# A change to a kernel

A Trainium2 kernel in raw Bass. Each change is traced through the code before it is run; then its result is given, and at the end why.

## The inputs

From the reference program:

~~~python
D_MODEL = 1024
BATCH = 1
SEQ = 2048
DEPTH = 1
DEC_BATCH = 8
DEC_SEQ = 1
PAST_LEN = 16384
PAGE_SIZE = 128
ML_HEADS = 4
ML_DK = D_MODEL // 8
ML_DV = D_MODEL // 8
ML_WIDTH = ML_HEADS * ML_DV
ML_QK_WIDTH = ML_HEADS * ML_DK
ML_CHUNK = 128
CM_HEADS = 4
CM_HEAD_DIM = D_MODEL // 8
CM_WIDTH = CM_HEADS * CM_HEAD_DIM
CM_CHUNK = 128
MIX_WIDTH = ML_WIDTH + CM_WIDTH
IN_SIZES = (ML_QK_WIDTH, ML_QK_WIDTH, ML_WIDTH, ML_WIDTH, ML_HEADS, ML_HEADS, CM_WIDTH, CM_WIDTH)
N_IN = sum(IN_SIZES)
D_FF = -(-8 * D_MODEL // (3 * 256)) * 256
N_MOD = 6
EPS = 1e-6
kernel_name = "hybrid_mlstm_chunkmlp_decode_step"
_drawn_inputs = setup_inputs
def setup_inputs(seed: int = 0) -> dict:
    key = jax.random.key(seed)
    ks = jax.random.split(key, 24)
    f = jnp.float32
    nrm = lambda k_, s: jax.random.normal(k_, s, f)
    inp = {}
    inp['x_prompt'] = nrm(ks[0], (BATCH, SEQ, D_MODEL))
    inp['x_sample'] = nrm(ks[1], (DEC_BATCH, DEC_SEQ, D_MODEL))
    inp['c_prompt'] = nrm(ks[2], (BATCH, D_MODEL))
    inp['c_sample'] = nrm(ks[3], (DEC_BATCH, D_MODEL))
    inp['state_mlstm_C'] = 0.5 * nrm(ks[4], (DEPTH, DEC_BATCH, ML_HEADS, ML_DV, ML_DK))
    inp['state_mlstm_n'] = 0.5 * nrm(ks[5], (DEPTH, DEC_BATCH, ML_HEADS, ML_DK))
    inp['state_mlstm_m'] = nrm(ks[6], (DEPTH, DEC_BATCH, ML_HEADS))
    inp['w_ada'] = nrm(ks[7], (DEPTH, D_MODEL, N_MOD * D_MODEL)) * D_MODEL ** -0.5
    inp['b_ada'] = 0.02 * nrm(ks[8], (DEPTH, N_MOD * D_MODEL))
    inp['g_norm1'] = 1.0 + 0.05 * nrm(ks[9], (DEPTH, D_MODEL))
    inp['w_in'] = nrm(ks[10], (DEPTH, D_MODEL, N_IN)) * D_MODEL ** -0.5
    f_bias = jnp.broadcast_to(jnp.linspace(3.0, 6.0, ML_HEADS, dtype=f), (DEPTH, ML_HEADS))
    i_bias = 0.1 * nrm(ks[11], (DEPTH, ML_HEADS))
    inp['b_gate'] = jnp.concatenate([i_bias, f_bias + 0.05 * nrm(ks[12], (DEPTH, ML_HEADS))], axis=-1)
    inp['g_mlstm_head'] = 1.0 + 0.05 * nrm(ks[13], (DEPTH, ML_HEADS, ML_DV))
    inp['ln_v_g'] = 1.0 + 0.05 * nrm(ks[14], (DEPTH, CM_HEADS, CM_HEAD_DIM))
    inp['ln_v_b'] = 0.02 * nrm(ks[15], (DEPTH, CM_HEADS, CM_HEAD_DIM))
    inp['w_s'] = nrm(ks[16], (DEPTH, CM_HEADS, CM_CHUNK, CM_CHUNK)) * CM_CHUNK ** -0.5
    inp['b_s'] = 1.0 + 0.1 * nrm(ks[17], (DEPTH, CM_HEADS, CM_CHUNK))
    inp['w_out'] = nrm(ks[18], (DEPTH, MIX_WIDTH, D_MODEL)) * MIX_WIDTH ** -0.5
    inp['g_norm2'] = 1.0 + 0.05 * nrm(ks[19], (DEPTH, D_MODEL))
    inp['w_gate_up'] = nrm(ks[20], (DEPTH, D_MODEL, 2 * D_FF)) * D_MODEL ** -0.5
    inp['w_down'] = nrm(ks[21], (DEPTH, D_FF, D_MODEL)) * D_FF ** -0.5
    inp['g_final'] = 1.0 + 0.05 * nrm(ks[22], (D_MODEL,))
    return inp
def setup_inputs(seed=0):
    import zlib
    import numpy as np
    out = dict(_drawn_inputs(seed))
    spreads = {}
    factors = {'g_mlstm_head': 4.37, 'ln_v_b': 2.856}
    for name, (base, spread) in spreads.items():
        noise = np.random.default_rng([zlib.crc32(name.encode()), seed]).standard_normal(out[name].shape)
        drawn = base * np.exp(spread * noise) if base else spread * noise
        out[name] = __import__('jax').numpy.asarray(drawn.astype(out[name].dtype))
    for name, factor in factors.items():
        out[name] = (out[name] * factor).astype(out[name].dtype)
    return out
~~~

## The kernel

This version passes the check below. Parts that the changes do not touch are left out, as marked.

~~~python
from contextlib import ExitStack
import concourse.bass as bass
from concourse import mybir
F32 = mybir.dt.float32
F32R = mybir.dt.float32r
BF16 = mybir.dt.bfloat16
ALU = mybir.AluOpType
ACT = mybir.ActivationFunctionType
AX = mybir.AxisListType
P = 128
D = 1024
KT = D // P
SEQ = 2048
BLK = 512
NBLK = SEQ // BLK
TT = BLK // P
# ... lines 17 to 23 left out
DFF = 2816
FT = DFF // P
# ... lines 26 to 37 left out
S_DOWN = S_UP + 2 * FT
OUT_Q = KT // 2
DOWN_Q = FT // 2
N_DOWN = 2 * DOWN_Q
QM = FT // 2
HB = BLK // 2
PIECES = ((0, 4), (4, 8), (8, QM))
SEVEN_K = ((0, 2), (2, 4), (4, 6), (6, 8), (8, 9), (9, QM))
# ... lines 46 to 55 stand in the diff
       20, "CMS", "CU0", 21, "CU1", "ML", 22, "CU2", 23, "CU3"]
SAMPLES = {2: ("SG", "SV"), 3: ("SW",), 4: ("SD",), 6: ("SC",), 7: ("C0", "C1"), 8: ("C2", "C3"),
# ... lines 58 to 61 left out
N_ADA = NMOD * D // BLK
# ... lines 63 to 65 left out
N_TH_IN = 7
# ... lines 67 to 70 left out
    def __init__(self, sem, per=0, before=0):
        self.sem, self.per, self.before = sem, per, before
    def at(self, blk, n):
        return blk * self.per + (self.before + n)
def hybrid_step(nc, x_prompt, x_sample, c_prompt, c_sample, state_C, state_n, state_m, w_ada, b_ada,
# ... lines 76 to 79 left out
    with ctx:
        base = 16896
        def place(name, shape, dt, at):
            return nc.alloc_sbuf_tensor_at(name, shape, dt, offset=base + at)
# ... lines 84 to 95 left out
        xn = place("xn", [P, KT, TT, P], F32, HL)
# ... lines 97 to 99 left out
        x_sb, X = new("x_sb", [P, TT, D], F32)
        x1, X1 = new("x1", [P, TT, D], F32)
        work, WK = new("work", [P, 4, BLK], F32)
# ... lines 103 to 105 left out
        raw2, _ = new("raw2", [P, KT, P], F32)
        kb = 1024
# ... lines 108 to 122 left out
        quad = place("quad", [P, QM, 4, HB], F32, U)
        part = place("part", [P, QM, 4, HB], F32R, U + 44 * kb)
# ... lines 125 to 135 stand in the diff
        vg = place("vg", [P, H, PN], F32, X1 + 4 * kb)
        k_tm = place("k_tm", [P, H, P], F32, X1 + 6 * kb + 128)
        col = place("col", [P, TT, P], F32, X1 + 8 * kb + 128)
        RT = place("RT", [P, BLK], F32, X1 + 10 * kb + 128)
        R1 = place("R1", [P, BLK], F32, X1 + 12 * kb + 128)
        CN, _ = new("CN", [P, H, PN], F32)
# ... lines 142 to 151 left out
        ident, _ = new("ident", [P, P], F32)
# ... lines 153 to 169 left out
        WD, _ = new("WD", [P, TT, H], F32)
        dd, _ = new("dd", [P, 4, H], F32)
        SS, _ = new("SS", [P, TT, H], F32)
# ... lines 173 to 175 left out
        MV, _ = new("MV", [P, TT, H, 2], F32)
# ... lines 177 to 229 left out
        for n, w in (("g", 8), ("pg", 8), ("bg", 8), ("nA", 4), ("e", 4), ("l", 4), ("lf", 4), ("mi", 4), ("m", 4),
                     ("m0", 4), ("em", 4), ("qk", 4), ("nq", 4), ("den", 4), ("den2", 4), ("quant", 16),
# ... lines 232 to 236 left out
        assert base + top[0] <= 229344, top[0]
        gt1 = place("gt1", [P, D], F32, U)
# ... lines 239 to 245 stand in the diff
        T = bank[2:4]
        SP_, EP_, N1, N2 = bank[4:8]
        def two_banks(first, step):
            return banks[:, first:first + step + 1:step, 0:2 * PN].rearrange("p b (h e) -> p b h e", e=PN)
        PV, QC, KV = two_banks(4, 2), two_banks(5, 2), two_banks(2, 1)
        s_gu = N1[:, 0:FT * 2 * NB].rearrange("p (i u b) -> p i u b", u=2, b=NB)
# ... lines 252 to 254 left out
        NT_BANK = [SP_, EP_, N1, N2]
        FIRST_NORM_BANK = [EP_, G[0], SP_, N1, N2, T[0], G[1], T[1]]
        UP_NORM_BANK = [G[0], SP_, EP_, N1, N2, T[0], T[1], G[1]]
        OUT_BANK = [G[0], T[0], T[1], G[1]]
        DOWN_BANK = [T[0], T[1], G[0], G[1]]
        SEVEN_BANK = {P1: T, P2: T, P5: G, P6: (N1, N2), P7: T, P3: G, P4: T}
        sems = {}
        def sem(name):
            if name not in sems:
                sems[name] = ctx.enter_context(nc.semaphore(name))
            return sems[name]
# ... lines 266 to 285 left out
        def signal(name, per, before=0):
            return Signal(sem(name), per, before)
        raw_in = [signal(f"raw_in{i}", 16 * (S_DOWN // 2 + 1)) for i in range(2)]
        sev_in = [signal(f"sev_in{i}", 16 * (NSEV // 3 - (i < 2))) for i in range(3)]
# ... lines 290 to 296 stand in the diff
        lo_done = signal("lo_done", NSLAB)
        slab_used = signal("slab_used", NSLAB, 1)
        evac = signal("evac", N_WIN + FT, 1)
        silu_done = signal("silu_done", FT, 1)
        gated = signal("gated", FT, 1)
        act_hi_done = signal("act_hi_done", FT)
        act_ready = signal("act_ready", FT)
        tile_ps = signal("tile_ps", 2 * (TT - 1))
# ... lines 305 to 311 stand in the diff
        ms = signal("ms", TT + 2, 1)
# ... lines 313 to 318 left out
        h32 = signal("h32", 2 * KT, KT)
        h_ready = signal("h_ready", 2 * KT, KT + 2)
# ... lines 321 to 364 left out
        def sev_product(n):
            prod, w = divmod(n, len(SEVEN_K))
            return prod, SEVEN_K[w], w == 0, w == len(SEVEN_K) - 1
        def sev_end(prod):
            return S_DOWN + len(SEVEN_K) * (prod + 1)
# ... lines 370 to 382 stand in the diff
        ada_v = w_ada[0].rearrange("(k p) n -> p k n", p=P)
# ... lines 384 to 388 left out
        down_v = w_down[0].rearrange("(k p) n -> p k n", p=P)
# ... lines 390 to 409 left out
        def _(sp):
            sp.dma_start(xs[0:NB, :], c_sample).then_inc(sem("c_in"), 16)
            sp.dma_start(xs[NB:R, :], c_prompt).then_inc(sem("cp_in"), 16)
            sp.dma_start(mod0[:, :], b_ada[:, 0:N_ADA0 * BLK].broadcast_to([R, N_ADA0 * BLK]))\
# ... lines 414 to 416 left out
            def load(blk, s, src, nk):
                if blk is not None:
                    sp.wait_ge(lo_done.sem, lo_done.at(blk, s - 1))
                sp.dma_start(raw[:, s % 2, 0:nk, :], src).then_inc(raw_in[s % 2].sem, 16)
# ... lines 421 to 427 stand in the diff
                if n < 2:
                    sp.wait_ge(lo_done.sem, lo_done.at(blk, S_DOWN + n - 1))
                    done = raw_in[n]
                else:
# ... lines 432 to 442 stand in the diff
                sp.dma_start(pairs(raw, s % 2), view[:, 2 * q:2 * q + 2, j * BLK:(j + 1) * BLK])\
                    .then_inc(raw_in[s % 2].sem, 16)
            def gate_row(done, dst, n, c0, c1):
                sp.dma_start(dst, gate_rows[n:n + 1, c0:c1].broadcast_to([P, c1 - c0])).then_inc(done.sem, 16)
            load_in(None, 0)
            load_in(None, 1)
            def sample_loads(s):
                if s == 3:
                    sp.wait_ge(sem("proj_out"), 16 * N_TH_IN)
                    for dst, src in ((proj[:, 0:GATE0], proj_rows[:, 0:GATE0]), (proj[:, GATE0:], proj_rows[:, U0:]),
                                     (sm["pg"][:, :], proj_rows[:, GATE0:U0])):
                        sp.dma_start(dst, src).then_inc(sem("proj_in"), 16)
                    for dst, src, single in ((sm["bg"][:, :], b_gate.broadcast_to([NB, 2 * H]), False),
# ... lines 456 to 459 left out
                        sp.dma_start(dst, src, allow_slow_non_contiguous=single).then_inc(sem("state_in"), 16)
                if s == 6:
                    sp.wait_ge(*once("vo_ps"))
                    for i, src in enumerate((ln_g, ln_b)):
                        sp.dma_start(lnrow[:, i, :], src.rearrange("o h e -> o (h e)").broadcast_to([NB, HW]))                            .then_inc(sem("srow_in"), 16)
# ... lines 465 to 473 left out
            def window_loads(blk, last=False):
                for s in range(2, N_WIN):
# ... lines 476 to 481 left out
                    if s == MAX_ROWS_AT + 1:
                        sp.wait_ge(max_out.sem, max_out.at(blk, 16))
                        for c in range(TT):
                            sp.dma_start(decay[:, c], max_rows[:, c * P:(c + 1) * P].unsqueeze(0)
                                         .broadcast_to([P, H, P])).then_inc(decay_in.sem, 16)
            def sp_block(blk):
                window_loads(blk)
                for n in range(N_OUT):
                    j, q = divmod(n, OUT_Q)
                    load_pair(blk, S_OUT + n, out_v, q, j)
                    if n == 0:
# ... lines 493 to 513 stand in the diff
                    sp.dma_start(raw[:, s, :, :], in_v[:, :, c:c + P]).then_inc(raw_in[s].sem, 16)
            def sp_last(blk):
# ... lines 516 to 524 left out
                for n in range(N_OUT):
                    j, q = divmod(n, OUT_Q)
                    load_pair(S_OUT + n, out_v, q, j)
                    if n == 0:
                        sp.wait_ge(sem("gates_out"), 64)
                        sp.wait_ge(b_done.sem, b_done.at(blk, TT))
                        gate_row(gt1_in, gt1[:, :], 0, 0, D)
                        sp.wait_ge(out_read.sem, out_read.at(blk, 0))
# ... lines 533 to 538 left out
                for n in range(N_DOWN):
                    j, q = divmod(n, DOWN_Q)
                    load_pair(S_DOWN + n, down_v, q, j)
                    if n == DOWN_Q + 4:
                        sp.wait_ge(out_read.sem, out_read.at(blk, 3 * TT))
# ... lines 544 to 548 left out
            for i in range(TT):
                sp.wait_ge(sem("y_row"), i + 1)
                sp.wait_ge(y_left.sem, y_left.at(NBLK - 1, i + 1))
                sp.dma_start(y_last[:, i, :], x1[:, i, :]).then_inc(sem("y_rows_out"), 16)
            sp.wait_ge(sem("y_rows_out"), 16 * TT)
        @block.gpsimd
        def _(pool):
            pool.memset(half[:, :], -0.5).then_inc(sem("z_ident"), 1)
            pool.memset(ident[:, :], 0.0).then_inc(sem("z_ident"), 1)
# ... lines 558 to 567 left out
            def power(done, out, src, width, rows):
                pool.tensor_tensor(out, src, half[0:rows, 0:width], ALU.pow).then_inc(done, 1)
# ... lines 570 to 572 left out
            def root(blk, n):
                pool.wait_ge(ms.sem, ms.at(blk, MEANS[n]))
                power(rs.sem, rrt[:, :], msq[:, :], TT, P)
            def tile_root(blk, i):
                pool.wait_ge(ms.sem, ms.at(blk, i + 1))
                t = i % TT
                power(rs.sem, rrt[:, t:t + 1], msq[:, t:t + 1], 1, P)
            pool.sem_inc(x1_free.sem, 1)
# ... lines 581 to 587 left out
            for m, ts in ((0, (4, 5)), (1, (10, 11))):
                for t in ts:
                    pool.wait_ge(thin_ev.sem, thin_ev.at(0, t + 1))
                    pool.dma_start(gate_rows[m:m + 1, t % 2 * BLK:(t % 2 + 1) * BLK], mod_rows(t)[NB:R, :])\
                        .then_inc(sem("gates_out"), 16)
# ... lines 593 to 610 left out
            def samples_mixing():
# ... lines 612 to 624 left out
                pool.tensor_tensor(by_head(lnrow[:, 0, :]), by_head(q8), each_head(sm["bs0"][:, :]), ALU.add).then_inc(done, 1)
# ... lines 626 to 676 stand in the diff
                    samples_state()
# ... lines 678 to 708 left out
                    state_out()
# ... lines 710 to 724 stand in the diff
                        pool.tensor_tensor(x1[:, i, 0:BLK], x1[:, i, 0:BLK], g_fin[:, 0:BLK], ALU.mult)\
# ... lines 726 to 731 left out
                else:
# ... lines 733 to 737 left out
                    pool.sem_inc(x1_free.sem, 1)
# ... lines 739 to 754 left out
        def _(act):
            def fetch(name, dst, src, single=False):
                act.dma_start(dst, src, allow_slow_non_contiguous=single).then_inc(sem(name), 16)
# ... lines 758 to 768 left out
            def squares(blk, n, x_tiles, c0=0, c1=D, part=0, rows=range(TT)):
                if n >= 0:
                    act.wait_ge(ms.sem, ms.at(blk, MEANS[n - 1]))
                before = {-1: -TT, 0: 0, 1: 2 * TT, 2: 3 * TT}[n] + part * TT
                for i in rows:
                    if n >= 0 or i > 0:
                        act.wait_ge(squared.sem, squared.at(blk, before + i))
                    act.activation((up_junk if n == 0 else junk)[:, c0:c1], x_tiles[:, i, c0:c1], ACT.Square,
                                   accum_out=ssum[:, part, i:i + 1]).then_inc(squared.sem, 1)
# ... lines 778 to 781 left out
            def load_ada(t):
                act.wait_ge(thin_used.sem, max(t - 1, N_ADA0))
                act.dma_start(thin_stage(t), ada_v[:, :, t * BLK:(t + 1) * BLK]).then_inc(thin_in[t % 4].sem, 16)
                if t >= N_ADA0 + 4:
                    act.wait_ge(sem("modT_ps"), t - 6)
                    act.wait_ge(sem("gates_out"), 32)
# ... lines 788 to 842 left out
            def split_hi_seven(blk, n):
                (m0, m1), (src, dst, _) = sev_product(n)[1], sev_slot(n)
# ... lines 845 to 851 stand in the diff
                act.wait_ge(raw_in[s].sem, raw_in[s].at(blk, 16 * (S_DOWN // 2 + 2)))
                act.wait_ge(slab_used.sem, slab_used.at(blk, NSLAB - 2 + s))
                act.activation(w_hi[:, s], raw[:, s], ACT.Copy).then_inc(hi_done.sem, 1)
            def first_product_out(blk):
                act.wait_ge(gated.sem, gated.at(blk, FT))
                for i in range(2):
                    if i == 0:
                        act.wait_ge(prod_ps.sem, prod_ps.at(blk, 1))
                    else:
                        act.wait_ge(slab_used.sem, slab_used.at(blk, sev_end(P1)))
                    act.activation(work[:, 2 + i], SEVEN_BANK[P1][i], ACT.Copy).then_inc(u_set.sem, 1)
# ... lines 863 to 869 stand in the diff
            def scale_right(blk, rows):
                act.wait_ge(rs.sem, rs.at(blk, MEANS[1]))
                for i in rows:
                    act.activation(xn[:, KT // 2:KT, i, :],
                                   x_sb[:, i, BLK:D].rearrange("p (k e) -> p k e", e=P), ACT.Copy,
                                   scale=rrt[:, i:i + 1]).then_inc(right_scaled.sem, 1)
# ... lines 876 to 882 stand in the diff
            def mix_slab(blk, s):
# ... lines 884 to 921 left out
            def act_block(blk, last, first=False):
                for step in PRE + MIX:
                    if isinstance(step, int):
                        if first and step == N_WIN // 2:
                            act.wait_ge(sem("gates_out"), 64)
# ... lines 927 to 1014 left out
                for n in range(0 if last else NSEV):
# ... lines 1016 to 1021 left out
                    prod, w = divmod(n, len(SEVEN_K))
# ... lines 1023 to 1077 left out
        def _(ve):
# ... lines 1079 to 1081 left out
            def link(ins):
                at["n"] += 1
                ins.then_inc(chain.sem, 1)
                if at["blk"] is None:
                    ve.wait_ge(chain.sem, at["n"])
                else:
                    ve.wait_ge(chain.sem, chain.at(at["blk"], at["n"]))
# ... lines 1089 to 1155 left out
            def thin_in_rows(t):
# ... lines 1157 to 1160 left out
                row = thin_rows(t)[:, 0:n]
# ... lines 1162 to 1171 left out
            def middle_columns():
                ve.wait_ge(sem("modT_ps"), 7)
                ps = turned(SP_, 2, 5)
# ... lines 1175 to 1405 left out
            def vs_center(blk):
                v = vs_tm[:, :, :, :].rearrange("p c h e -> p (c h) e")
                mean = MV[:, :, :, 0].rearrange("p c h -> p (c h)")
                ve.tensor_tensor(v, v, each_head(mean), ALU.subtract).then_inc(lnv_done.sem, 1)
# ... lines 1410 to 1439 left out
            def out_tiles(blk, j):
# ... lines 1441 to 1444 left out
                for i in range(TT):
                    tile_ready(blk, 0, j, i, S_OUT + (j + 1) * OUT_Q)
                    link(ve.tensor_tensor(x1[:, i, cols], OUT_BANK[i][:, :], gt1[:, cols], ALU.mult))
                    ve.sem_inc(out_read.sem, 1)
                    ve.tensor_tensor(x1[:, i, cols], x1[:, i, cols], x_sb[:, i, cols], ALU.add)\
                        .then_inc(zadd.sem, 1)
# ... lines 1451 to 1454 left out
            def down_tiles(blk, j, ending=False):
                cols = slice(j * BLK, (j + 1) * BLK)
                ve.wait_ge(gt2_in.sem, gt2_in.at(blk, 16 * (j + 1)))
                if ending:
                    ve.wait_ge(sem("s_read"), N_OUT + 2 * FT + N_DOWN)
                    ve.tensor_copy(s_ev[:, :], SP_[:, :]).then_inc(sem("s_evict"), 1)
                    left_mean(blk, 3 * TT)
                for i in range(TT):
                    tile_ready(blk, 1, j, i, S_DOWN + (j + 1) * DOWN_Q)
                    ve.wait_ge(zadd.sem, zadd.at(blk, (2 + j) * TT + i))
                    link(ve.tensor_tensor(work[:, 0], DOWN_BANK[i][:, :], work[:, 1], ALU.mult))
                    ve.sem_inc(out_read.sem, 1)
                    ve.tensor_tensor(x1[:, i, cols], x1[:, i, cols], work[:, 0], ALU.add)\
                        .then_inc(zadd.sem, 1)
# ... lines 1469 to 1476 left out
            def split_lo_seven(blk, n):
                (m0, m1), (src, hi, lo) = sev_product(n)[1], sev_slot(n)
                ve.wait_ge(hi_done.sem, hi_done.at(blk, S_DOWN + n + 1))
                src, hi, lo = (sev_flat(t, m1 - m0) for t in (src, hi, lo))
                ve.tensor_tensor(lo, src, hi.bitcast(F32), ALU.subtract).then_inc(lo_done.sem, 1)
            def product_ready(blk, prod, i):
                if i == 0:
# ... lines 1484 to 1504 stand in the diff
                    ve.wait_ge(u_set.sem, u_set.at(blk, i + 1))
                    ve.tensor_tensor(work[:, 2 + i], work[:, 2 + i], SEVEN_BANK[P6][i], ALU.add).then_inc(sev_read.sem, 1)
                for i in range(2):
# ... lines 1508 to 1519 stand in the diff
                    rows_11(blk)
                elif n == sev_end(P6) - S_DOWN:
# ... lines 1522 to 1533 stand in the diff
                    ve.scalar_tensor_tensor(out=x1[:, i, BLK:D], in0=x1[:, i, BLK:D], scalar=rrt[:, i:i + 1],
                                            in1=g_fin[:, BLK:D], op0=ALU.mult, op1=ALU.mult).then_inc(sem("y_row"), 1)
# ... lines 1536 to 1557 left out
            def sample_residual(ps, turned, gate, src, out):
                ve.wait_ge(sem("s_turn"), turned)
                ps = ps[:, 0:KT * NB].rearrange("p (k b) -> p k b", b=NB)
# ... lines 1561 to 1563 left out
            def sample_mean(n):
                ve.wait_ge(sem("s_sum_ps"), n)
                ps = EP_[:, KT * NB:] if n == 1 else N2
# ... lines 1567 to 1588 left out
            def ve_block(blk, last, first=False):
# ... lines 1590 to 1660 left out
                def gate_tile(i, m=None, kappa=0):
                    split_lo(blk, S_UP + 1, j=i * 2)
# ... lines 1663 to 1668 stand in the diff
                        out = quad[:, bass.ds(m, 1), kappa::2, :].rearrange("p o t e -> p (o t) e")
                        ve.tensor_tensor(out, both(work[:, 2]), both(G[1][:, :]), ALU.mult).then_inc(gated.sem, 1)
                        ve.wait_ge(act_hi_done.sem, act_hi_done.at(blk, 1) + i)
# ... lines 1672 to 1677 stand in the diff
                    ve.tensor_tensor(act_lo[:, bass.ds(i, 1), :], work[:, 3:4, :],
                                     act_hi[:, bass.ds(i, 1), :].bitcast(F32), ALU.subtract)\
                        .then_inc(act_ready.sem, 1)
                if first:
                    for i in range(2 * N_TH_IN):
                        gate_tile(i, i // 2, i % 2)
                        if i % 2 == 1 and i > 1:
                            thin_in_rows(TH_IN + i // 2 - 1)
                    thin_in_rows(TH_IN + N_TH_IN - 1)
                if last:
# ... lines 1688 to 1696 stand in the diff
                    ve.tensor_copy(C_end[:, :, :], heads(EP_))
# ... lines 1698 to 1708 left out
                for n in range(NSEV + 1):
                    seven_out(blk, n)
                    if n + 2 < NSEV:
# ... lines 1712 to 1717 stand in the diff
                            .then_inc(ms.sem, 1)
                    if n == LEFT_AT:
                        scale_left(blk)
                    norm_tiles(blk, 1, NORM_AFTER.get(n - 1, ()))
# ... lines 1722 to 1724 left out
            ve_block(0, False, first=True)
            with ve.Fori(1, NBLK - 1) as blk:
# ... lines 1727 to 1729 left out
            ve.tensor_copy(s_y[0:NB, BLK:D], NT_BANK[1][0:NB, :]).then_inc(sem("s_done"), 1)
        @block.tensor
        def _(pe):
# ... lines 1733 to 1748 left out
            pe.sem_inc(thin_ev.sem, 2)
            pe.sem_inc(h_ready.sem, 2)
# ... lines 1751 to 1753 left out
            pe.transpose(T[0][:, 0:NPR], prm[:, :], ident[0:NPR, 0:NPR]).then_inc(sem("small_ps"), 1)
            def spatial_constants(step):
                if step == 0:
                    pe.wait_ge(sem("ws_masked"), 1)
                    pe.wait_ge(h32.sem, h32.at(0, 0))
# ... lines 1759 to 1885 left out
            def tile_product(out, slot, x_hi, x_lo, k0, i, start, stop, before_k=None):
                lo, hi = pairs(w_lo, slot), pairs(w_hi, slot)
# ... lines 1888 to 1895 left out
            def seven_products(blk):
                for n in range(NSEV):
                    prod, (m0, m1), begins, ends = sev_product(n)
                    _, hi, lo = sev_slot(n)
                    pe.wait_ge(lo_done.sem, lo_done.at(blk, S_DOWN + n + 1))
                    for i in range(2):
                        if begins and prod == P2:
                            pe.wait_ge(u_set.sem, u_set.at(blk, i + 1))
                        if begins and prod in (P7, P3, P4):
                            pe.wait_ge(sev_read.sem, sev_read.at(blk, {P7: 0, P3: 4, P4: 6}[prod] + i + 1))
                        for m in range(m0, m1):
                            if i == 0 and prod <= P2:
                                pe.wait_ge(act_ready.sem, act_ready.at(blk, 2 * m + prod + 1))
                            if i == 0 and prod > P2 and m % 4 == 0:
                                pe.wait_ge(part_lo.sem, part_lo.at(blk, 3 * (prod - P5) + m // 4 + 1))
                            x_hi, x_lo = (part[:, m, 2 * (prod % 2) + j, i * P:(i + 1) * P] for j in range(2))
                            w = slice((m - m0) * BLK, (m - m0 + 1) * BLK)
                            high, low = (sev_flat(t, 2)[:, w] for t in (hi, lo))
                            out = SEVEN_BANK[prod][i]
                            start = begins and m == m0 and prod in (P1, P5, P6, P7)
                            stop = ends and m == m1 - 1
# ... lines 1917 to 1919 left out
                        if ends and i == 0:
# ... lines 1921 to 1928 stand in the diff
                mm(out[:, 0:KT * NB], onerow[:, :], s_sq[:, :, :].rearrange("p k b -> p (k b)"), start=True,
# ... lines 1930 to 1934 left out
            def up_norm(blk, last):
                def turn(i, ks):
                    for k in ks:
                        if i == 0 and k in (0, 5, 6, 7):
                            pe.wait_ge(out_read.sem, out_read.at(blk, TT + {0: 1, 5: 2, 6: 3, 7: 4}[k]))
# ... lines 1940 to 1946 left out
                for k in range(KT // 2, KT):
                    if last and UP_NORM_BANK[k] is N2:
                        pe.wait_ge(sem("s_evict"), 1)
                    for i in range(TT):
# ... lines 1951 to 1963 stand in the diff
                for k in range(KT):
                    w = slice(H * k, H * k + P)
                    if k == 0:
                        pe.wait_ge(h32.sem, h32.at(0, FIRST_NORM_BANK.index(G[0]) + 1 - KT))
# ... lines 1968 to 1974 left out
            def gates(blk):
                pe.wait_ge(h32.sem, h32.at(blk, 0))
# ... lines 1977 to 2232 left out
~~~

## The check

Each version is built for the chip and then run in the instruction-level simulator with its race detector on. The run must end, and the outputs must be finite and agree with the reference within bounds. A version can fail by a data race, a semaphore race, a deadlock, NaN or inf, wrong values, a read of memory that it has not written, or a refusal by the build. The simulator fills memory that was never written with NaN and refuses most reads of bytes that still belong to an earlier tile. The race detector takes semaphore waits and drains, with what follows from them, as order. Queue order serves between TensorE's matmuls and transposes, except in the row-tile case below; on another engine it does not order a compute instruction's write after an earlier compute instruction's read, whatever the distance. It also counts as data races, when nothing orders them, two engines on one PSUM bank and 32-partition quadrant, reads included; two matmuls from different row tiles of one tiling mode into one bank and quadrant; and two Pool instructions in which different Q7 cores both read or both write the same 16 partitions, the cores being counted from each operand's start partition. A wait on an engine's compute instruction covers its earlier compute instructions. Most reads of SBUF or PSUM bytes last written under another tensor's name are refused, padding included.

## Change 1, to the kernel above

~~~diff
--- before.py
+++ after.py
@@ -46,10 +46,10 @@
 NSEV = 7 * len(SEVEN_K)
 NSLAB = S_DOWN + NSEV
 P1, P2, P5, P6, P7, P3, P4 = range(7)
-NORM_AFTER = {31: (0, 1), 33: (2, 3), 37: (4, 5), 39: (6, 7)}
-SQUARES_AT = (20, 21, 22, 23)
-MEAN_AT, LEFT_AT, RIGHT_AT = 25, 28, (28, 29)
-G1_AT = 18
+NORM_AFTER = {22: (0, 1), 27: (2, 3), 33: (4, 5), 38: (6, 7)}
+SQUARES_AT = (13, 14, 15, 16)
+MEAN_AT, LEFT_AT, RIGHT_AT = 18, 20, (20, 21)
+SUMS_AT = {1: 0, 2: 1, 3: 2, 4: 3, 5: 4, 6: 5, 7: 6, 8: 7, 9: 8, 10: 9, 11: 10, 12: 11}
 MAX_ROWS_AT = 9
 PRE = [0, 1, 2, 3, "R1", 4, "V0", "R2", 5, "V1", "R3", 6, "V2", 7, "R4", "V3", 8, 9, "COL", 10, "WD", 11]
 MIX = ["A0", 12, "B0", 13, "A1", 14, "B1", 15, "A2", "GV", 16, "B2", 17, "VST", 18, "A3", 19, "SO", "B3",
@@ -125,11 +125,10 @@
         s_quad = place("s_quad", [P, QM, HB], F32, X)
         w2_hi, w2_lo = (place("w2_" + n, [P, KT, P], F32R, HT + at * kb) for n, at in (("hi", 8), ("lo", 12)))
         w3_hi, w3_lo = (place("w3_" + n, [P, KT, P], F32R, U + at * kb) for n, at in (("hi", 0), ("lo", 4)))
-        wd_in = place("wd_in", [P, 2, D], F32, X)
-        wd_sums = place("wd_sums", [P, 4, BLK], F32, X + 8 * kb)
+        wd_tmp = place("wd_tmp", [P, 7, BLK], F32, X)
+        gate_full = raw2[:, :, :].rearrange("p k n -> p (k n)")
         both = lambda ap: ap.rearrange("p (a b) -> p a b", b=HB)
         t_sum = [quad[:, 2 + 2 * i:4 + 2 * i, 0, :] for i in range(2)]
-        gate_right = quad[:, 6:8, 0, :]
         next_tmp = [quad[:, 8:10, i, :] for i in range(2)]
         E_sb = place("E_sb", [P, H, P], F32, X1)
         P_sb = place("P_sb", [P, H, P], F32, X1 + 2 * kb)
@@ -239,7 +238,7 @@
         gate_rows = nc.dram_tensor("gate_rows", [2, D], F32).ap()
         max_rows = nc.dram_tensor("max_rows", [H, BLK], F32).ap()
         proj_rows = nc.dram_tensor("proj_rows", [NB, N_IN], F32).ap()
-        wd_scratch = nc.dram_tensor("wd_scratch", [4, P, QM, BLK], F32).ap()
+        wd_scratch = nc.dram_tensor("wd_scratch", [7, P, QM, BLK], F32).ap()
         banks = ctx.enter_context(nc.psum_tensor("banks", [P, 8, 512], F32))
         bank = [banks[:, i, :] for i in range(8)]
         G = bank[0:2]
@@ -290,7 +289,9 @@
         prod_ps = signal("prod_ps", 7)
         u_set = signal("u_set", 2)
         sev_read = signal("sev_read", 12)
-        quad_sum = signal("quad_sum", 12)
+        quad_sum = signal("quad_sum", 4 * QM)
+        wd_scaled = signal("wd_scaled", 0)
+        wd_summed = signal("wd_summed", 0)
         part_hi = signal("part_hi", 15)
         part_lo = signal("part_lo", 15)
         hi_done = signal("hi_done", NSLAB)
@@ -305,7 +306,7 @@
         out_read = signal("out_read", 2 * TT, 1)
         zadd = signal("zadd", 4 * TT)
         gt1_in = signal("gt1_in", 16)
-        gt2_in = signal("gt2_in", 32)
+        gt2_in = signal("gt2_in", 0)
         x_in = signal("x_in", 16)
         x_next = signal("x_next", 1)
         squared = signal("squared", 4 * TT, TT)
@@ -370,13 +371,13 @@
         def sev_slot(n):
             if n % 3 < 2:
                 return raw[:, n % 3], w_hi[:, n % 3], w_lo[:, n % 3]
-            return (raw2, w2_hi, w2_lo) if n < 36 else (raw2, w3_hi, w3_lo)
+            return (raw2, w2_hi, w2_lo) if n < 33 else (raw2, w3_hi, w3_lo)
         def sev_flat(t, nk):
             return t.rearrange("p k n -> p (k n)")[:, 0:nk * BLK]
         def sev_landed(n):
             return sev_in[n % 3], 16 * (n // 3 + (n % 3 == 2))
         def piece_source(prod, m0, m1):
-            return {P5: s_quad[:, m0:m1, :], P6: s_quad[:, m0:m1, :], P7: quad[:, m0:m1, 2, :],
+            return {P5: s_quad[:, m0:m1, :], P6: quad[:, m0:m1, 0, :], P7: quad[:, m0:m1, 2, :],
                     P3: quad[:, m0:m1, 1, :], P4: quad[:, m0:m1, 3, :]}[prod]
         def each_head(ap, n=P):
             return ap.unsqueeze(2).broadcast_to([ap.shape[0], ap.shape[1], n])
@@ -421,7 +422,6 @@
             def load_in(blk, s):
                 c = IN_COLS[s]
                 load(blk, s, in_v[:, :, c:c + P], KT)
-            even_odd = w_down[0].rearrange("(m t p) n -> p t m n", t=2, p=P)
             def load_seven(blk, n):
                 prod, (m0, m1), _, _ = sev_product(n)
                 dst = sev_slot(n)[0]
@@ -432,11 +432,7 @@
                     if n > 2:
                         sp.wait_ge(lo_done.sem, lo_done.at(blk, S_DOWN + n - 2))
                     done = sev_in[n % 3]
-                if prod in (P1, P2, P3):
-                    kappa, c = {P1: (0, 0), P2: (1, 0), P3: (1, BLK)}[prod]
-                    src = even_odd[:, kappa, m0:m1, c:c + BLK]
-                else:
-                    src = wd_scratch[{P5: 0, P6: 1, P7: 2, P4: 3}[prod], :, m0:m1, :]
+                src = wd_scratch[(0, 2, 1, 5, 4, 3, 6)[prod], :, m0:m1, :]
                 sp.dma_start(sev_flat(dst, m1 - m0).rearrange("p (k n) -> p k n", n=BLK), src).then_inc(done.sem, 16)
             def load_pair(blk, s, view, q, j):
                 sp.wait_ge(lo_done.sem, lo_done.at(blk, s - 1))
@@ -493,21 +489,15 @@
                         sp.wait_ge(sem("gates_out"), 64)
                         sp.wait_ge(b_done.sem, b_done.at(blk, TT))
                         gate_row(gt1_in, gt1[:, :], 0, 0, D)
-                        sp.wait_ge(out_read.sem, out_read.at(blk, 0))
-                        gate_row(gt2_in, work[:, 1], 1, 0, BLK)
                 with sp.Fori(0, FT) as i:
                     for u in range(2):
                         sp.wait_ge(lo_done.sem, lo_done.at(blk, S_UP + u - 1) + i * 2)
                         sp.dma_start(raw[:, u, :, :], up_v[:, :, bass.ds(i * P + u * DFF, P)])\
                             .then_inc(raw_in[u].sem, 16)
                 for n in range(NSEV):
-                    if n == len(SEVEN_K) * P5:
-                        sp.wait_ge(sem("wd_out"), 16 * QM)
+                    if n < len(SEVEN_K):
+                        sp.wait_ge(sem("wd_out"), 16 * SEVEN_K[n][1])
                     load_seven(blk, n)
-                    if n == G1_AT:
-                        sp.wait_ge(quad_sum.sem, quad_sum.at(blk, 9))
-                        sp.dma_start(gate_right, gate_rows[1:2, BLK:D].rearrange("o (a b) -> o a b", b=HB)
-                                     .broadcast_to([P, 2, HB])).then_inc(gt2_in.sem, 16)
                 for s in range(2):
                     sp.wait_ge(lo_done.sem, lo_done.at(blk, NSLAB - 2 + s))
                     c = IN_COLS[s]
@@ -626,51 +616,17 @@
                 pool.wait_ge(done, 5)
                 pool.tensor_tensor(q8, lnrow[:, 0, :], u8, ALU.mult).then_inc(done, 1)
             def down_sums():
+                pool.wait_ge(sem("gates_out"), 64)
+                pool.dma_start(gate_full, gate_rows[1:2, :].broadcast_to([P, D])).then_inc(sem("wd_gate"), 16)
                 pool.wait_ge(zadd.sem, zadd.at(0, 2 * TT))
                 pairs_v = w_down[0].rearrange("(m t p) n -> m p t n", t=2, p=P)
-                done = sem("wd_sum")
                 for m in range(QM):
-                    if m > 0:
-                        pool.wait_ge(done, 4 * m)
-                    pool.dma_start(wd_in[:, :, :], pairs_v[m]).then_inc(sem("wd_in"), 16)
-                    pool.wait_ge(sem("wd_in"), 16 * (m + 1))
-                    if m > 0:
-                        pool.wait_ge(sem("wd_out"), 16 * m)
-                    b11, b12, b21, b22 = (wd_in[:, i, j * BLK:(j + 1) * BLK] for i in range(2) for j in range(2))
-                    pool.tensor_tensor(wd_sums[:, 0], b12, b11, ALU.subtract).then_inc(done, 1)
-                    pool.tensor_tensor(wd_sums[:, 2], b22, b12, ALU.subtract).then_inc(done, 1)
-                    pool.wait_ge(done, 4 * m + 1)
-                    pool.tensor_tensor(wd_sums[:, 1], b22, wd_sums[:, 0], ALU.subtract).then_inc(done, 1)
-                    pool.wait_ge(done, 4 * m + 3)
-                    pool.tensor_tensor(wd_sums[:, 3], b21, wd_sums[:, 1], ALU.subtract).then_inc(done, 1)
-                    pool.wait_ge(done, 4 * m + 4)
-                    pool.dma_start(wd_scratch[:, :, m, :].rearrange("q p n -> p q n"), wd_sums[:, :, :])\
+                    pool.dma_start(wd_tmp[:, 0:4, :].rearrange("p (t j) n -> p t (j n)", t=2), pairs_v[m])\
+                        .then_inc(sem("wd_in"), 16)
+                    pool.wait_ge(wd_summed.sem, m + 1)
+                    pool.dma_start(wd_scratch[:, :, m, :].rearrange("q p n -> p q n"), wd_tmp[:, :, :])\
                         .then_inc(sem("wd_out"), 16)
-                pool.wait_ge(sem("wd_out"), 16 * QM)
-            def quad_sums(blk):
-                def total(first, out, a, b, op):
-                    for i, (m0, m1) in enumerate(PIECES):
-                        pool.tensor_tensor(out(m0, m1), a(m0, m1), b(m0, m1), op).then_inc(quad_sum.sem, 1)
-                    pool.wait_ge(quad_sum.sem, quad_sum.at(blk, first + 3))
-                s = lambda m0, m1: s_quad[:, m0:m1, :]
-                a11, a12, a21, a22 = (lambda m0, m1, q=q: quad[:, m0:m1, q, :] for q in range(4))
-                def low_parts(prod):
-                    for i, (m0, m1) in enumerate(PIECES):
-                        n = 3 * (prod - P5) + i + 1
-                        pool.wait_ge(part_hi.sem, part_hi.at(blk, n))
-                        hi, lo = (part[:, m0:m1, 2 * (prod % 2) + j, :] for j in range(2))
-                        pool.tensor_tensor(lo, piece_source(prod, m0, m1), hi.bitcast(F32), ALU.subtract)\
-                            .then_inc(part_lo.sem, 1)
-                    pool.wait_ge(part_lo.sem, part_lo.at(blk, 3 * (prod - P5) + 3))
-                pool.wait_ge(gated.sem, gated.at(blk, FT))
-                pool.wait_ge(act_ready.sem, act_ready.at(blk, FT))
-                total(0, s, a21, a22, ALU.add)
-                total(3, a21, a11, a21, ALU.subtract)
-                low_parts(P5)
-                total(6, s, s, a11, ALU.subtract)
-                low_parts(P6)
-                total(9, a12, a12, s, ALU.subtract)
-                return low_parts
+                    pool.wait_ge(sem("wd_out"), 16 * (m + 1))
             def pool_block(blk, last, first=False):
                 if last:
                     samples_mixing()
@@ -710,15 +666,13 @@
                 if not last:
                     if first:
                         down_sums()
-                    low_parts = quad_sums(blk)
+                    pool.wait_ge(part_lo.sem, part_lo.at(blk, 3))
+                    pool.wait_ge(quad_sum.sem, quad_sum.at(blk, 9 if first else 4 * QM))
                     pool.dma_start(x_sb[:, :, :], x_v[bass.ds(blk + 1, 1)].rearrange("o p i d -> p (o i) d"))\
                         .then_inc(x_in.sem, 16)
                     pool.wait_ge(x_in.sem, x_in.at(blk, 32))
                     pool.sem_inc(x_next.sem, 1)
-                    low_parts(P7)
-                    low_parts(P3)
                     root(blk, 1)
-                    low_parts(P4)
                 if last:
                     pool.wait_ge(squared.sem, squared.at(blk, 3 * TT))
                     for i in range(TT):
@@ -845,7 +799,7 @@
                 done, count = sev_landed(n)
                 act.wait_ge(done.sem, done.at(blk, count))
                 act.wait_ge(slab_used.sem, slab_used.at(blk, S_DOWN + max(n - 2, 0)))
-                if n == 38:
+                if n == 35:
                     act.wait_ge(part_lo.sem, part_lo.at(blk, 13))
                 act.activation(sev_flat(dst, m1 - m0), sev_flat(src, m1 - m0), ACT.Copy).then_inc(hi_done.sem, 1)
             def split_hi_next(blk, s):
@@ -863,7 +817,8 @@
             def high_part(blk, prod, i):
                 m0, m1 = PIECES[i]
                 if prod != P4:
-                    act.wait_ge(quad_sum.sem, quad_sum.at(blk, {P5: 0, P7: 3, P6: 6, P3: 9}[prod] + i + 1))
+                    first = {P5: 0, P7: 3, P6: 6, P3: 9}[prod] + i + 1
+                    act.wait_ge(quad_sum.sem, quad_sum.at(blk, first if isinstance(blk, int) else 4 * QM))
                 act.wait_ge(slab_used.sem, slab_used.at(blk, sev_end(prod - 2)))
                 act.activation(part[:, m0:m1, 2 * (prod % 2), :], piece_source(prod, m0, m1), ACT.Copy)\
                     .then_inc(part_hi.sem, 1)
@@ -876,7 +831,7 @@
             def norm_tile(blk, n, k, a_col, b_col):
                 act.wait_ge(trx.sem, trx.at(blk, n * KT + k + 1))
                 act.wait_ge(h_ready.sem, h_ready.at(blk, n * KT + k - 1))
-                ps = UP_NORM_BANK[k] if n == 0 else NT_BANK[k % 4] if n == 1 else FIRST_NORM_BANK[k]
+                ps = UP_NORM_BANK[k] if n == 0 else NT_BANK[k % 2] if n == 1 else FIRST_NORM_BANK[k]
                 out = next_tmp[k % 2] if n == 1 else work[:, 2 + k % 2]
                 act.activation(out, both(ps[:, :]) if n == 1 else ps[:, :], ACT.Identity,
                                scale=a_col[:, k:k + 1], bias=b_col[:, k:k + 1]).then_inc(h32.sem, 1)
@@ -1484,21 +1439,13 @@
                     ve.wait_ge(prod_ps.sem, prod_ps.at(blk, prod + 1))
                 else:
                     ve.wait_ge(slab_used.sem, slab_used.at(blk, sev_end(prod)))
-            def gained(blk, i, row, j, gate, src):
-                link(ve.tensor_tensor(both(work[:, 0]), src, gate, ALU.mult))
-                out = x1[:, row, j * BLK:(j + 1) * BLK]
-                ve.tensor_tensor(out, out, work[:, 0], ALU.add).then_inc(zadd.sem, 1)
-                ve.wait_ge(zadd.sem, zadd.at(blk, i))
-            gate_left = both(work[:, 1])
             def rows_11(blk):
-                ve.wait_ge(gt2_in.sem, gt2_in.at(blk, 16))
                 for i in range(2):
                     product_ready(blk, P2, i)
-                    link(ve.tensor_tensor(both(work[:, 0]), both(SEVEN_BANK[P2][i]), gate_left, ALU.mult))
+                    out = x1[:, i, 0:BLK]
+                    ve.tensor_tensor(out, out, SEVEN_BANK[P2][i], ALU.add).then_inc(zadd.sem, 1)
+                    ve.wait_ge(zadd.sem, zadd.at(blk, 2 * TT + i + 1))
                     ve.sem_inc(sev_read.sem, 1)
-                    out = x1[:, i, 0:BLK]
-                    ve.tensor_tensor(out, out, work[:, 0], ALU.add).then_inc(zadd.sem, 1)
-                    ve.wait_ge(zadd.sem, zadd.at(blk, 2 * TT + i + 1))
             def sums_u(blk):
                 for i in range(2):
                     product_ready(blk, P6, i)
@@ -1508,12 +1455,48 @@
                     ve.wait_ge(sev_read.sem, sev_read.at(blk, 3 + i))
                     ve.tensor_tensor(t_sum[i], both(work[:, 2 + i]), both(SEVEN_BANK[P5][i]), ALU.add)\
                         .then_inc(sev_read.sem, 1)
-            def rows_with(blk, prod, j, gate, parts, row0, count):
+            def rows_with(blk, prod, j, parts, row0, count):
                 for i in range(2):
                     product_ready(blk, prod, i)
                     link(ve.tensor_tensor(both(work[:, 0]), parts[i], both(SEVEN_BANK[prod][i]), ALU.add))
                     ve.sem_inc(sev_read.sem, 1)
-                    gained(blk, 2 * TT + count + i + 1, row0 + i, j, gate, both(work[:, 0]))
+                    out = x1[:, row0 + i, j * BLK:(j + 1) * BLK]
+                    ve.tensor_tensor(out, out, work[:, 0], ALU.add).then_inc(zadd.sem, 1)
+                    ve.wait_ge(zadd.sem, zadd.at(blk, 2 * TT + count + i + 1))
+            def low_part(blk, prod, i):
+                m0, m1 = PIECES[i]
+                hi, lo = (part[:, m0:m1, 2 * (prod % 2) + j, :] for j in range(2))
+                ve.wait_ge(part_hi.sem, part_hi.at(blk, 3 * (prod - P5) + i + 1))
+                ve.tensor_tensor(lo, piece_source(prod, m0, m1), hi.bitcast(F32), ALU.subtract)\
+                    .then_inc(part_lo.sem, 1)
+            def quad_total(which, ms):
+                a11, a12, a21, a22 = (quad[:, ms, q, :] for q in range(4))
+                s1 = s_quad[:, ms, :]
+                out, a, b, op = ((s1, a21, a22, ALU.add), (a21, a11, a21, ALU.subtract), (a11, s1, a11, ALU.subtract),
+                                 (a12, a12, a11, ALU.subtract))[which]
+                ve.tensor_tensor(out, a, b, op).then_inc(quad_sum.sem, 1)
+            def quad_piece(n):
+                which, i = divmod(n, 3)
+                if which >= 2:
+                    ve.wait_ge(quad_sum.sem, {2: 0, 3: 6}[which] + i + 1)
+                quad_total(which, slice(*PIECES[i]))
+            def quad_tile(blk, m):
+                for which in range(4):
+                    if which >= 2:
+                        ve.wait_ge(quad_sum.sem, quad_sum.at(blk, {2: 1, 3: 3}[which]) + m * 4)
+                    quad_total(which, bass.ds(m, 1))
+            def down_scale(m, t):
+                if t == 0:
+                    ve.wait_ge(sem("wd_gate"), 16)
+                    ve.wait_ge(sem("wd_in"), 16 * (m + 1))
+                row = wd_tmp[:, 2 * t:2 * t + 2, :].rearrange("p j n -> p (j n)")
+                ve.tensor_tensor(row, row, gate_full, ALU.mult).then_inc(wd_scaled.sem, 1)
+            def down_sum(m, j):
+                ve.wait_ge(wd_scaled.sem, 5 * m + (2, 2, 4, 5)[j])
+                b = [wd_tmp[:, i] for i in range(7)]
+                out, in0, in1 = ((b[4], b[3], b[1]), (b[1], b[1], b[0]), (b[5], b[3], b[1]), (b[6], b[2], b[5]))[j]
+                done = wd_summed if j == 3 else wd_scaled
+                ve.tensor_tensor(out, in0, in1, ALU.subtract).then_inc(done.sem, 1)
             def seven_out(blk, n):
                 u_sum = [both(work[:, 2 + i]) for i in range(2)]
                 if n == sev_end(P2) - S_DOWN:
@@ -1522,12 +1505,11 @@
                     sums_u(blk)
                 elif n == sev_end(P7) - S_DOWN:
                     ve.wait_ge(sev_read.sem, sev_read.at(blk, 6))
-                    ve.wait_ge(gt2_in.sem, gt2_in.at(blk, 32))
-                    rows_with(blk, P7, 1, gate_right, t_sum, 2, 2)
+                    rows_with(blk, P7, 1, t_sum, 2, 2)
                 elif n == sev_end(P3) - S_DOWN:
-                    rows_with(blk, P3, 1, gate_right, u_sum, 0, 4)
+                    rows_with(blk, P3, 1, u_sum, 0, 4)
                 elif n == NSEV:
-                    rows_with(blk, P4, 0, gate_left, u_sum, 2, 6)
+                    rows_with(blk, P4, 0, u_sum, 2, 6)
             def final_rows(blk):
                 def right_half(i):
                     ve.wait_ge(rs.sem, rs.at(blk, TT + i + 1))
@@ -1663,6 +1645,9 @@
                     ve.wait_ge(evac.sem, evac.at(blk, N_WIN + 1) + i)
                     ve.tensor_tensor(work[:, 2], work[:, 2], G[0][:, :], ALU.mult).then_inc(silu_done.sem, 1)
                     split_lo(blk, S_UP + 2, j=i * 2)
+                    if first and kappa == 1:
+                        for j in range(4):
+                            down_sum(m, j)
                     ve.wait_ge(slab_used.sem, slab_used.at(blk, S_UP + 2) + i * 2)
                     ve.wait_ge(silu_done.sem, silu_done.at(blk, 1) + i)
                     if not last:
@@ -1672,6 +1657,11 @@
                         ve.tensor_tensor(part[:, bass.ds(m, 1), 2 * kappa + 1, :], quad[:, bass.ds(m, 1), kappa, :],
                                          part[:, bass.ds(m, 1), 2 * kappa, :].bitcast(F32), ALU.subtract)\
                             .then_inc(act_ready.sem, 1)
+                        if first and kappa == 0:
+                            for t in range(2):
+                                down_scale(m, t)
+                        if not first and kappa == 1:
+                            quad_tile(blk, m)
                         return
                     ve.tensor_tensor(work[:, 3], work[:, 2], G[1][:, :], ALU.mult).then_inc(gated.sem, 1)
                     ve.wait_ge(act_hi_done.sem, act_hi_done.at(blk, 1) + i)
@@ -1688,9 +1678,12 @@
                     with ve.Fori(0, FT) as i:
                         gate_tile(i)
                 else:
-                    with ve.Fori(N_TH_IN if first else 0, QM) as m:
-                        for kappa in range(2):
-                            gate_tile(m * 2 + kappa, m, kappa)
+                    for i in range(2 * N_TH_IN, FT if first else 0):
+                        gate_tile(i, i // 2, i % 2)
+                    if not first:
+                        with ve.Fori(0, QM) as m:
+                            for kappa in range(2):
+                                gate_tile(m * 2 + kappa, m, kappa)
                 ve.wait_ge(slab_used.sem, slab_used.at(blk, S_DOWN))
                 if last:
                     ve.wait_ge(sem("fin_ps"), 1)
@@ -1712,6 +1705,15 @@
                         split_lo_seven(blk, n + 2)
                     elif n != NSEV - 1:
                         split_lo(blk, NSLAB + (n == NSEV))
+                    if first and n in SUMS_AT:
+                        if SUMS_AT[n] == 0:
+                            ve.wait_ge(sem("wd_out"), 16 * QM)
+                        quad_piece(SUMS_AT[n])
+                        if SUMS_AT[n] == 11:
+                            ve.sem_inc(quad_sum.sem, 4 * QM - 12)
+                    prod, w = divmod(n, len(SEVEN_K))
+                    if P2 <= prod < P4 and w < len(PIECES):
+                        low_part(blk, prod + 1, w)
                     if n == MEAN_AT:
                         ve.wait_ge(squared.sem, squared.at(blk, 3 * TT))
                         ve.tensor_scalar(msq[:, :], ssum[:, 0, :], 1.0 / D, EPS, ALU.mult, ALU.add)\
@@ -1921,8 +1923,6 @@
                             ins.then_inc(prod_ps.sem, 1)
                     ins.then_inc(slab_used.sem, 1)
                     if n in NORM_AFTER:
-                        if n == min(NORM_AFTER):
-                            pe.wait_ge(sev_read.sem, sev_read.at(blk, 4))
                         norm_out(blk, NORM_AFTER[n])
             def sample_sum(out):
                 pe.wait_ge(sem("s_sq"), sums_done[0] + 1)
@@ -1951,13 +1951,13 @@
                         turn(i, (k,))
             def norm_out(blk, ks):
                 for k in ks:
-                    if k >= 4:
-                        pe.wait_ge(h32.sem, h32.at(blk, KT + k - 3))
+                    if k >= 2:
+                        pe.wait_ge(h32.sem, h32.at(blk, KT + k - 1))
                     for i in range(TT):
                         if k % 4 == 0:
                             half_scaled = left_scaled if k == 0 else right_scaled
                             pe.wait_ge(half_scaled.sem, half_scaled.at(blk, i + 1))
-                        ins = pe.transpose(NT_BANK[k % 4][:, i * P:(i + 1) * P], xn[:, k, i, :], ident[:, :])
+                        ins = pe.transpose(NT_BANK[k % 2][:, i * P:(i + 1) * P], xn[:, k, i, :], ident[:, :])
                     ins.then_inc(trx.sem, 1)
             def first_products():
                 slab_ready(0, 0)
~~~

### Trace

1. Diff in order.
- Schedule constants: NORM_AFTER, SQUARES_AT and MEAN_AT/LEFT_AT/RIGHT_AT move earlier. G1_AT goes and SUMS_AT comes in.
- Buffers: `wd_in`, `wd_sums` and `gate_right` go. `wd_tmp` [P,7,BLK] is placed at X, and `gate_full` is a view of raw2.
- DRAM: `wd_scratch` goes from 4 to 7 planes.
- Semaphores: quad_sum's per-block count goes from 12 to 44. wd_scaled and wd_summed are new, and gt2_in's per becomes 0.
- sev_slot switches at 33 instead of 36. P6's piece source becomes quad plane 0.
- SP: every seven-load comes from `wd_scratch`, with wd_out waits by n. The gate-2 rows are dropped.
- Pool: `down_sums` becomes DMA only. `quad_sums` and the low parts leave Pool.
- ACT: the n == 35 wait, high_part's count and NT_BANK[k % 2].
- VE: the gate multiplies go. low_part, quad_total, quad_piece, quad_tile, down_scale and down_sum are added.
- PE: the sev_read wait goes, and the h32 wait becomes k >= 2 with KT+k-1.

2. Algebra of the planes. `wd_tmp[:, 0:4]` holds b11, b12, b21, b22 from `(t j)`. down_sum makes b[4]=b22-b12, b[1]=b12-b11, b[5]=b22-b[1], b[6]=b21-b[5]. The old sums were b12-b11, b22-that, b22-b12 and b21-the second. The table `(0, 2, 1, 5, 4, 3, 6)[prod]` gives P1 b11, P2 b21, P5 b12-b11, P6 b[5], P7 b22-b12, P3 b22 and P4 b[6]. The mapping matches. Scaling the columns by the gate commutes with all of it, since b11/b21 take the left gate half and b12/b22 the right. b22-b12 lies in one half, but b12-b11 mixes halves, and Winograd's form tolerates that because the scaling happens before the sums.

3. Space. `wd_tmp` takes 7*2048 = 14336 bytes inside x_sb's 16384. `gate_full` is 4096 bytes, exactly raw2. No growth follows.

4. Does raw2 get overwritten while `gate_full` is still needed? The first load to it is n=2. SP has by then waited for `lo_done` S_DOWN-1 at n=0, which is the first split of gate_tile(21). The last down_scale is in gate_tile(20), earlier on VE, so the wait covers it. Closed.

5. Pool and VE handshake, m=0. Pool sends the DMA (wd_in 16), VE waits `16 * (m + 1)` = 16, scales two rows (wd_scaled 1, 2), and sums in gate_tile(1). wd_summed becomes 1, Pool stores, wd_out reaches 16, and Pool loads m=1. At m=10 VE waits for 176 and wd_summed ends at 11. Counts agree: five wd_scaled increments per m, being two scales plus j=0..2. No cycle appears in the printed lines.

6. Order inside down_sum, m=0. Waits are `5 * m + (2, 2, 4, 5)[j]`.
- j=0 waits 2, reads b[3] and b[1], writes b[4], and raises wd_scaled to 3 on completion.
- j=1 waits 2 again, reads b[1] and b[0], and **writes b[1]**.

Is j=1's write ordered after j=0's read of b[1]? The value 2 is reached by the two scales, before j=0 starts. No wait for 3 stands between them, and the four calls are adjacent in `for j in range(4): down_sum(m, j)`. Issue order on VectorE does not order a write after an earlier read under the stated check. The Trainium skill's VectorE page also calls the per-op DRAIN a start-to-start gap and not a data-visibility fence. So this is a write after read over 2 KiB per partition with nothing ordering it. It repeats with waits 27, 27 at m=5 and 52, 52 at m=10.

7. Could a later wait rescue it? j=2 waits 5m+4, which comes only after j=1 has been issued. The removed Pool code had a wait (`done, 4 * m + 1`) and wrote separate tiles (`wd_sums[:, 0]`), never overwriting b12. The in-place b[1] is what is new. The suspicion stands.

8. quad_tile, blocks 1 and 2. which=0 computes s1 = a21 + a22. which=1 writes a21 from `(a21, a11, a21, ALU.subtract)` with no wait, as waits exist only for `which >= 2`. Then which=2 waits `{2: 1}` + 4m, satisfied by which=0, and writes a11, which which=1 read, whose completion is only count 2. Two more unordered write-after-read pairs follow. The old `total` waited `first + 3` after each group. These occur later than step 6.

9. quad_piece in block 0. At n=1..3 which=0 runs, and at 4..6 which=1 overwrites a21. Waits from split_lo_seven on hi_done lie between and might order some pairs through ACT; the lines between are partly left out, so nothing is rested on this. The last piece is followed by `ve.sem_inc(quad_sum.sem, 4 * QM - 12)`. Whether that increment can precede a piece's completion is not needed for the verdict.

10. x_sb reuse. Pool's x_in load waits part_lo 3 and quad_sum 9 (block 0) or 44. s_quad's readers are the P5 high and low parts and which=2, counted to 9. Covered. wd_tmp under s_quad is closed by the `wd_out` 16*QM wait before quad_piece(0).

11. PE norms now use two banks, SP_ and EP_, with `h32` KT+k-1: k=2 waits for one norm tile of this group, which frees bank 0. The removed sev_read wait guarded N1/N2, the P6 banks, which NT_BANK[k % 2] no longer touches. Operands of the new VE ops are SBUF float32 on full partitions, legal.

12. Weighing. The step 6 pair is adjacent, identical in bytes, and unordered on every schedule. It is met in block 0's gate tiles, before the step 8 pairs. The forecast is a data race on `wd_tmp[:, 1]` between down_sum j=0's read and j=1's write.

Verdict before the run: it fails with a data race (chance of passing: 6 in 100).

### Result

The version failed with a data race.

~~~text
RaceCondition: Single-core race (core 0)
READ(quad_76) without proper synchronization with prior op WRITE(quad_76) which is Activation instruction #303, but this READ is only synchronized with Activation instructions through #301.
Prior Instruction I-2029 : ACT Activation wait:S[h_ready]>=18 out=[dt.float32@quad_76_set+8448:[[11264, 128], [1024, 2], [1, 256]]] in=[dt.float32@banks_set+2560:[[4096, 128], [1, 512]], dt.float32@modT_104_set+1:[[48, 128], [1, 1]], dt.float32@A1_106_set+1:[[8, 128], [1, 1]], 0] func=ActivationFunctionType.Identity  update:S[h32]++1
Current Instruction I-2047 : ACT Activation wait:S[slab_used]>=101 out=[dt.float32r@part_77_set+8704:[[11264, 128], [1024, 3], [1, 256]]] in=[dt.float32@quad_76_set+8448:[[11264, 128], [1024, 3], [1, 256]], 0, 1, 0] func=ActivationFunctionType.Copy  update:S[part_hi]++1
~~~

## Trying a fix

The prior write, Activation #303, is `norm_tile` k = 1: bank 5, `A1` column 1, quad+8448 = 8*1024+256, plane 1, m 8:10, which is `next_tmp[1]`. The current read is `high_part(blk, P3, 2)`: plane 1, m 8:11, into part+8704. By the message it is synchronized only through #301. `NORM_AFTER` now puts k = 1 after product 22, while P3's high part waits for `sev_end(P6)`, after product 23, so the norm tile destroys P3's source; a wait alone would keep wrong values. `next_tmp[1]` needs dead bytes. Plane 0 is P6's source, finished at `part_lo` 6, which product 22 waits for; m 6:8 there was `gate_right`, now removed, and `t_sum` holds m 2:6. The unordered VectorE overwrites of steps 6 and 8, their twins in `quad_piece`, and the unwaited `sem_inc` are mended too.

~~~diff
--- before.py
+++ after.py
@@ -130,5 +130,5 @@
         both = lambda ap: ap.rearrange("p (a b) -> p a b", b=HB)
         t_sum = [quad[:, 2 + 2 * i:4 + 2 * i, 0, :] for i in range(2)]
-        next_tmp = [quad[:, 8:10, i, :] for i in range(2)]
+        next_tmp = [quad[:, 8 - 2 * i:10 - 2 * i, 0, :] for i in range(2)]
         E_sb = place("E_sb", [P, H, P], F32, X1)
         P_sb = place("P_sb", [P, H, P], F32, X1 + 2 * kb)
@@ -1478,11 +1478,11 @@
             def quad_piece(n):
                 which, i = divmod(n, 3)
-                if which >= 2:
-                    ve.wait_ge(quad_sum.sem, {2: 0, 3: 6}[which] + i + 1)
+                if which >= 1:
+                    ve.wait_ge(quad_sum.sem, 3 * (which - 1) + i + 1)
                 quad_total(which, slice(*PIECES[i]))
             def quad_tile(blk, m):
                 for which in range(4):
-                    if which >= 2:
-                        ve.wait_ge(quad_sum.sem, quad_sum.at(blk, {2: 1, 3: 3}[which]) + m * 4)
+                    if which >= 1:
+                        ve.wait_ge(quad_sum.sem, quad_sum.at(blk, which) + m * 4)
                     quad_total(which, bass.ds(m, 1))
             def down_scale(m, t):
@@ -1493,5 +1493,5 @@
                 ve.tensor_tensor(row, row, gate_full, ALU.mult).then_inc(wd_scaled.sem, 1)
             def down_sum(m, j):
-                ve.wait_ge(wd_scaled.sem, 5 * m + (2, 2, 4, 5)[j])
+                ve.wait_ge(wd_scaled.sem, 5 * m + (2, 3, 4, 5)[j])
                 b = [wd_tmp[:, i] for i in range(7)]
                 out, in0, in1 = ((b[4], b[3], b[1]), (b[1], b[1], b[0]), (b[5], b[3], b[1]), (b[6], b[2], b[5]))[j]
@@ -1711,4 +1711,5 @@
                         quad_piece(SUMS_AT[n])
                         if SUMS_AT[n] == 11:
+                            ve.wait_ge(quad_sum.sem, 12)
                             ve.sem_inc(quad_sum.sem, 4 * QM - 12)
                     prod, w = divmod(n, len(SEVEN_K))
~~~

Both norm buffers now lie in plane 0, at m 8:10 and 6:8, apart from `t_sum`. Every use of P6's source precedes `part_lo` 6, so product 22 and `trx` order the first norm writes. Each added wait asks only for counts that earlier VectorE instructions raise, so no cycle arises and no total changes. The main risk is a second early-schedule conflict in left-out lines or in a later block, hidden until now. Chance of passing: 77 in 100.

The patched version passed the check.

The run confirms that the patched version passes; it was not run on a chip. Moving `next_tmp` cures the overwrite and gives up none of the earlier schedule. The waits added in `quad_piece`, `quad_tile`, `down_sum` and before `sem_inc` were not tested alone, so the pass does not show that they were needed. Starting `NORM_AFTER` after P3's low parts would be another place, at the cost of part of the change.

## Why change 1 failed

The rule is that scratch may take only bytes whose last reader has finished. Before the change Pool finished `low_parts(P3)` and only then ran `root(blk, 1)`, whose `rs` the norm's scaling waits for. That wait is printed in `scale_right`; k = 1 lies in the left half, and the body of `scale_left` is left out, so for that half the wait is inferred. The change moved the low parts to VectorE and left `root` without that order. On a chip P3's source would hold normalised values even under perfect ordering.

The trace in hindsight. The forecast of a data race was right, but its place was wrong: step 12 names `wd_tmp[:, 1]`, while the message names `quad`. No step compared `next_tmp` with the sources in `piece_source`.

The pairs of steps 6 and 8 were not what the failing run reported. The patched version orders them.

Step 4, "the first split of gate_tile(21)", is false: by the slab indices, count S_DOWN-1 = 75 is the second split of gate_tile(20), before its `down_scale`. The n=1 wait, for 76, covers raw2. `split_lo`'s body is left out.

Step 11 decided the miss: it checked the banks, not the destination. Its "SBUF float32" is also inexact: `low_part` writes into `part`, which is F32R. Step 9 left open whether the `sem_inc` can run early; the patched version puts a wait before it, untested alone.

To carry over. When a stage is moved earlier in a schedule and writes scratch that aliases live data, list each reader that still needs the live data in those exact bytes, and see that the first scratch write is ordered after that reader's completion.
